# A change to a kernel

A Trainium2 kernel in raw Bass. Each change is traced through the code before it is run; then its result is given, and at the end why.

## The inputs

From the reference program:

~~~python
D_MODEL = 1024
BATCH = 1
SEQ = 128
DEPTH = 1
DEC_BATCH = 1
DEC_SEQ = 256
PAST_LEN = 128
GRID_W = 64
POOL_WIDTH = 512
POOL_GROUPS = 4
POOL_GROUP_DIM = POOL_WIDTH // POOL_GROUPS
POOL_WINDOWS = (2, 4, 8, 16)
MLSTM_HEADS = 4
MLSTM_HEAD_DIM = 128
MLSTM_WIDTH = MLSTM_HEADS * MLSTM_HEAD_DIM
MIX_WIDTH = POOL_WIDTH + MLSTM_WIDTH
N_DIR = 2
GATE_COLS = N_DIR * 2 * MLSTM_HEADS
IN_COLS = POOL_WIDTH + 4 * MLSTM_WIDTH + GATE_COLS
CHUNK = 64
N_EXPERTS = 64
TOP_K = 6
N_EXPERT_GROUPS = 8
TOPK_GROUPS = 4
EXPERT_DIM = 256
SHARED_DIM = 256
ROUTED_SCALE = 2.5
N_MOD = 6
EPS = 1e-6
kernel_name = "hybrid_pool_mlstm_moe_flow_step"
_drawn_inputs = setup_inputs
def setup_inputs(seed: int = 0) -> dict:
    key = jax.random.key(seed)
    ks = jax.random.split(key, 26)
    D = D_MODEL
    H, Dh = MLSTM_HEADS, MLSTM_HEAD_DIM
    def nrm(k, shape, s):
        return jax.random.normal(k, shape, jnp.float32) * s
    def gain(k):
        return 1.0 + nrm(k, (DEPTH, D), 0.05)
    b_i = nrm(ks[0], (DEPTH, N_DIR, 1, H), 0.1)
    b_f = 3.0 + 3.0 * jax.random.uniform(ks[1], (DEPTH, N_DIR, 1, H), jnp.float32)
    return {
        "x_prompt": nrm(ks[2], (BATCH, SEQ, D), 1.0),
        "x_sample": nrm(ks[3], (DEC_BATCH, DEC_SEQ, D), 1.0),
        "state_C": nrm(ks[4], (DEC_BATCH, DEPTH, N_DIR, H, Dh, Dh), 0.3),
        "state_n": nrm(ks[5], (DEC_BATCH, DEPTH, N_DIR, H, Dh), 0.3),
        "state_m": nrm(ks[6], (DEC_BATCH, DEPTH, N_DIR, H), 1.0),
        "c": nrm(ks[7], (DEC_BATCH, D), 1.0),
        "c_ctx": nrm(ks[8], (D,), 1.0),
        "w_ada": nrm(ks[9], (DEPTH, D, N_MOD * D), 0.5 * D ** -0.5),
        "b_ada": nrm(ks[10], (DEPTH, N_MOD * D), 0.1),
        "g_pre_mix": gain(ks[11]),
        "w_in": nrm(ks[12], (DEPTH, D, IN_COLS), D ** -0.5),
        "b_gate": jnp.concatenate([b_i, b_f], axis=2),
        "w_pool": nrm(ks[13], (DEPTH, POOL_GROUPS, POOL_GROUP_DIM, POOL_GROUP_DIM), POOL_GROUP_DIM ** -0.5),
        "pool_scale": 1.0 + nrm(ks[14], (DEPTH, POOL_WIDTH), 0.1),
        "w_out": nrm(ks[15], (DEPTH, MIX_WIDTH, D), MIX_WIDTH ** -0.5),
        "g_post_mix": gain(ks[16]),
        "g_pre_ffn": gain(ks[17]),
        "w_router": nrm(ks[18], (DEPTH, D, N_EXPERTS), D ** -0.5),
        "b_router": nrm(ks[19], (DEPTH, N_EXPERTS), 0.01),
        "w_expert_gu": nrm(ks[20], (DEPTH, N_EXPERTS, D, 2 * EXPERT_DIM), D ** -0.5),
        "w_expert_down": nrm(ks[21], (DEPTH, N_EXPERTS, EXPERT_DIM, D), EXPERT_DIM ** -0.5),
        "w_shared_gu": nrm(ks[22], (DEPTH, D, 2 * SHARED_DIM), D ** -0.5),
        "w_shared_down": nrm(ks[23], (DEPTH, SHARED_DIM, D), SHARED_DIM ** -0.5),
        "g_post_ffn": gain(ks[24]),
    }
def setup_inputs(seed=0):
    import zlib
    import numpy as np
    out = dict(_drawn_inputs(seed))
    spreads = {}
    factors = {'g_post_ffn': 4.048}
    for name, (base, spread) in spreads.items():
        noise = np.random.default_rng([zlib.crc32(name.encode()), seed]).standard_normal(out[name].shape)
        drawn = base * np.exp(spread * noise) if base else spread * noise
        out[name] = __import__('jax').numpy.asarray(drawn.astype(out[name].dtype))
    for name, factor in factors.items():
        out[name] = (out[name] * factor).astype(out[name].dtype)
    return out
~~~

## The kernel

This version passes the check below. Parts that the changes do not touch are left out, as marked.

~~~python
from contextlib import ExitStack
import numpy as np
import concourse.bass as bass
from concourse import mybir
P = 128
D = 1024
NC = D // P
T_CTX, T_LAT = 128, 256
T = T_CTX + T_LAT
NT = T // P
GRID_W = 64
WINDOWS = (2, 4, 8, 16)
H = 4
# ... lines 14 to 29 left out
FIXED = 4
TRIPLES = 6
# ... lines 32 to 43 left out
def plan():
    three = list(range(FIXED, FIXED + TRIPLES))
# ... lines 46 to 52 left out
    for _, name in where:
        if name == "3+1":
            groups.append([(three.pop(0), 3), (one.pop(0), 1)])
# ... lines 56 to 59 left out
    assert not three and not two and not one and len(groups) == FIXED // 2 + total
    out = []
    for g in groups:
        first, made = 0, []
        for r, n in g:
            assert n == blocks_of(r)
            made.append((r, first, n))
            first += n
        assert first == 4
# ... lines 69 to 104 left out
def box(n, w):
    m = np.zeros((n, n))
    for t in range(n):
        lo, hi = max(t - w // 2, 0), min(t + w - w // 2, n)
        m[t, lo:hi] = 1.0 / (hi - lo)
    return m
def pool_constants():
    c = np.zeros((P, len(WINDOWS), T_CTX + 2 * T_LAT), np.float32)
    for g, w in enumerate(WINDOWS):
        c[:, g, 0:T_CTX] = (box(T_CTX, w) - np.eye(T_CTX)).T
        lat = (np.kron(box(T_LAT // GRID_W, w), box(GRID_W, w)) - np.eye(T_LAT)).T
        c[:, g, T_CTX:] = lat.reshape(2, P, T_LAT).transpose(1, 0, 2).reshape(P, 2 * T_LAT)
# ... lines 117 to 120 left out
    def add(self, instruction):
        instruction.then_inc(self.semaphore, 1)
        self.count = self.count + 1
    def wait(self):
        self.engine.wait_ge(self.semaphore, self.count)
    def link(self, instruction):
        self.add(instruction)
        self.wait()
def build_layer(nc, t_in, t_out):
    with ExitStack() as ctx:
        cursor = [(nc.sbuf_base + 31) // 32 * 32]
        def at(name, shape, offset, dt=F32):
            return nc.alloc_sbuf_tensor_at(name, shape, dt, offset=offset)
# ... lines 134 to 143 left out
        def sem(name):
            return ctx.enter_context(nc.semaphore(name))
# ... lines 146 to 152 left out
        tT_lo = at("tT_lo", [P, NC, T], cursor[0], F32R)
        hT_at = cursor[0]
        hT = place("hT", [P, NC, T])
        w_hi = [at(f"w_hi{k}", [P, NC // 2, MW], tail[k], F32R) for k in range(2)]
        tT_hi = [at(f"tT_hi{k}", [P, NC // 2, T], tail[2 + k], F32R) for k in range(2)]
# ... lines 158 to 166 left out
        BC = region(24576)
        Z = region(49152)
# ... lines 169 to 176 left out
        xn = at("xn", [P, NT, D], BC)
        g_in = at("g_in", [36, T], BC)
        g_lf = at("g_lf", [36, T], BC + 1536)
        g_t = at("g_t", [36, T], BC + 3072)
        g_b = at("g_b", [36, T], BC + 4608)
        g_u = at("g_u", [36, T], BC + 6144)
        g_mx = at("g_mx", [36, T], BC + 7680)
# ... lines 184 to 191 stand in the diff
        w_pool = at("w_pool", [P, len(WINDOWS), P], BC + 21248)
        g_nat = at("g_nat", [36, 3, T], BC + 15104)
        bc = at("bc", [P, 6, D], BC)
        hgT = at("hgT", [P, NC, P], BC)
        y_hi = at("y_hi", [P, D], BC + 4096, F32R)
        y_lo = at("y_lo", [P, D], BC + 8192, F32R)
        sil = at("sil", [P, F], BC + 12288)
        act = at("act", [P, 2, P], BC + 13312)
        actT = at("actT", [P, 2, P], BC + 14336)
        onehot = [at("onehot0", [P, NT, P], BC + 15360, F32R), at("onehot1", [P, NT, P], BC + 16896, F32R)]
        onehotT = [at("onehotT0", [P, NT, P], BC + 18432, F32R), at("onehotT1", [P, NT, P], Z + 24576, F32R)]
        posm = at("posm", [P, NT, NE], BC + 19968)
        comb = at("comb", [P, NT, NE], BC + 20736)
        comb2 = at("comb2", [P, NT, NE, 2], BC + 21984, F32R)
        wsl = at("wsl", [P, 2], BC + 21536)
        rank0 = at("rank0", [P, N_OVER + 2], BC + 21568)
# ... lines 208 to 214 left out
        poolm = at("poolm", [P, len(WINDOWS), T_CTX + 2 * T_LAT], Z + 32832)
# ... lines 216 to 218 left out
        modT = at("modT", [P, 2, NC, 2], Z + 47584)
# ... lines 220 to 263 left out
        psum = ctx.enter_context(nc.psum_tensor("psum", [P, 8 * 512], F32))
        def bank(b, a=0, z=512):
            return psum[:, 512 * b + a:512 * b + z]
        x_in, ct_in, const_in = sem("x_in"), sem("ct_in"), sem("const_in")
        rows_in, gate_in, pool_in = sem("rows_in"), sem("gate_in"), sem("pool_in")
# ... lines 269 to 277 left out
        mod_a_ready, h1_act, h1_dve = sem("mod_a_ready"), sem("h1_act"), sem("h1_dve")
        wgp_ready, gates_done, z_done, z_act, z_dve = (
            sem("wgp_ready"), sem("gates_done"), sem("z_done"), sem("z_act"), sem("z_dve"))
        abs_ready, soft_ready, scans_ready, w_ready, nat_ready = (
            sem("abs_ready"), sem("soft_ready"), sem("scans_ready"), sem("w_ready"), sem("nat_ready"))
        gT_done, gT_ready, em_ready, ktok_done, ktok_ready = (
            sem("gT_done"), sem("gT_ready"), sem("em_ready"), sem("ktok_done"), sem("ktok_ready"))
        w_hi_ready, w_lo_ready, half_used = sem("w_hi_ready"), sem("w_lo_ready"), sem("half_used")
        th_ready, tl_ready, mhi_ready = sem("th_ready"), sem("tl_ready"), sem("mhi_ready")
# ... lines 287 to 315 left out
        def rows_to_dram(engine, m, first, end, semaphore):
            engine.dma_start(mod_dram[m, first:end, :].rearrange("i (j x) -> j i x", j=4), modrow[m:m + 97:32, first:end, :])\
                .then_inc(semaphore, 16)
        def row_from_dram(engine, dst, m, first, semaphore):
            engine.dma_start(dst, mod_dram[m:m + 1, first:first + 2, :].rearrange("m i x -> m (i x)").broadcast_to([P, D]))\
                .then_inc(semaphore, 16)
        w_ada = t_in["w_ada"][0].rearrange("(p c) n -> p c n", c=NC)
        w_in = t_in["w_in"][0].rearrange("(c p) n -> p c n", p=P)
        w_out = t_in["w_out"][0].rearrange("(c p) n -> p c n", p=P)
        w_sgu = t_in["w_shared_gu"][0].rearrange("(p c) n -> p c n", c=NC)
        w_sdn = t_in["w_shared_down"][0].rearrange("(p j) n -> p j n", j=2)
# ... lines 327 to 333 stand in the diff
        assert len(order) % SLOTS == 0 and chunk["s"] % SLOTS == SLOTS - 1
        def chunk_source(name):
            if name[0] == "a" and name != "a":
                i = int(name[1:])
                return w_ada[:, :, 512 * i:512 * (i + 1)]
            if name[0] == "w":
# ... lines 340 to 346 left out
        z_units = ([("q", i) for i in range(H)] + [("k", i) for i in range(H)] + [("v", i) for i in range(NT)]
                   + [("o", i) for i in range(NT)] + [("u", i) for i in range(NT)])
        by_act = [n for n, (w, _) in enumerate(z_units) if w in "qko"]
        by_dve = [n for n, (w, _) in enumerate(z_units) if w in "vu"]
        ends = {n: w for n, (w, _) in enumerate(z_units) if n + 1 == len(z_units) or z_units[n + 1][0] != w}
        def wait_chunk(engine, name):
            engine.wait_ge(gu_used[chunk[name] % SLOTS], chunk[name] // SLOTS + 1)
        def wait_unit(engine, n):
            if n in ends:
                wait_chunk(engine, ends[n])
# ... lines 357 to 367 stand in the diff
                if half == 0:
                    engine.wait_ge(half_used, k // 2)
                else:
                    wait_chunk(engine, w)
        def low(engine, k):
            w, half = SPLIT[k]
            s = chunk[w] % SLOTS
            cs = slice(4 * half, 4 * half + 4)
            engine.wait_ge(w_hi_ready, k + 1)
            engine.tensor_tensor(w_lo[s][:, cs, :], w_gu[s][:, cs, :], w_hi[half][:, :, :].bitcast(F32), ALU.subtract)\
                .then_inc(w_lo_ready, 1)
        def three(t, out, lhs, rhs, start, stop):
            t.matmul(out, lhs[0], rhs[0], start=start, stop=False)
            t.matmul(out, lhs[0], rhs[1], start=False, stop=False)
            return t.matmul(out, lhs[1], rhs[0], start=False, stop=stop)
        SH_BANK = [0, 2, 4]
        STEPS = 8
        def natural(d, tile):
            if d == 0:
                return slice(P * tile, P * tile + P)
            first = T_CTX - 1 if tile == 0 else T - 1 - P * (tile - 1)
            last = first - P
            return slice(first, last if last >= 0 else None, -1)
# ... lines 391 to 420 left out
        def _(sp):
# ... lines 422 to 424 left out
            for i, name in enumerate(order):
# ... lines 426 to 485 left out
        def _(a):
            own = Chain(a, act_own)
            a.wait_ge(zeroed, 1)
            for m, name in enumerate(("c_ctx", "c")):
# ... lines 490 to 495 left out
            for i in range(NT):
                own.link(a.activation(hT[:, 0:4, 0:D // 4], x[:, i, :].rearrange("p (a b) -> p a b", a=4), ACT.Square,
                                      accum_out=sum_sq[:, i:i + 1]))
            a.activation(sum_sq, sum_sq, ACT.Sqrt, bias=eps, scale=1.0 / D).then_inc(sq_ready, 1)
            def high(k):
                w, half = SPLIT[k]
                i = chunk[w]
                a.wait_ge(gu_in[i % SLOTS], 16 * (i // SLOTS + 1))
# ... lines 504 to 519 stand in the diff
            a.dma_start(c0n[:, :, 0:DH], t_in["state_C"][0, 0].rearrange("d h k v -> k (d h) v")).then_inc(state_in, 16)
            with nc.allow_non_contiguous_dma(reason="a few hundred single values"):
                a.dma_start(pool_scale, t_in["pool_scale"][0].rearrange("(g e) -> e g", e=P)).then_inc(pool_in, 16)
                a.dma_start(c0n[:, :, DH:DV].rearrange("p r o -> p (r o)"),
                            t_in["state_n"][0, 0].rearrange("d h k -> k (d h)")).then_inc(state_in, 16)
            a.dma_start(w_router[:, :, :], t_in["w_router"][0].rearrange("(p c) n -> p c n", c=NC)).then_inc(router_in, 16)
            a.dma_start(b_router[:, :], t_in["b_router"][0:1, :].broadcast_to([P, NE])).then_inc(router_in, 16)
            def z_evac(n):
                w, i = z_units[n]
                wait_unit(a, n)
                if w == "q":
                    a.activation(qT[:, i, :], bank(z_bank(n), 0, T), ACT.Copy).then_inc(z_act, 1)
                elif w == "k":
# ... lines 533 to 555 stand in the diff
                    .then_inc(grow2_in, 16)
            high(6)
            high(7)
            a.wait_ge(gT_ready, 1)
            a.activation(emT[:, :, :], gT[:, 1, :, :], ACT.Exp, scale=-1.0).then_inc(em_ready, 1)
            high(8)
            for n in range(11, 14):
                z_evac(n)
            high(9)
            high(10)
            high(11)
            a.wait_ge(ktok_done, 1)
            a.activation(k_tok[:, :], bank(0), ACT.Copy).then_inc(ktok_ready, 1)
            a.wait_ge(pool_in, 48)
            def pool_out(g):
                a.wait_ge(yp_done, g + 1)
                a.activation(hT[:, g, :], bank(4 + g % 2, 0, T), ACT.Copy, scale=pool_scale[:, g:g + 1])\
                    .then_inc(yp_ready, 1)
            for g in range(4):
# ... lines 575 to 577 left out
                a.activation(dT[g % 2][:, :], bank(2 + g % 2, 0, T), ACT.Copy).then_inc(dT_ready, 1)
# ... lines 579 to 585 left out
            a.activation(tT_hi[0][:, :, :], hT[:, 0:4, :], ACT.Copy).then_inc(th_ready, 1)
            def numerators(n):
# ... lines 588 to 592 left out
                for i in range(1, NT):
                    a.activation(nd[n % 2][:, i, :], bank(7, DV * (i - 1), DV * i), ACT.Copy,
                                 scale=gT[:, 2, i, row:row + 1]).then_inc(nd_ready, 1)
                a.activation(c0n[:, row, :], bank(7, 2 * DV, 3 * DV), ACT.Copy).then_inc(c_ready, 1)
            def exponentials(n):
# ... lines 598 to 601 left out
                a.activation(kw[n % 2][:, :], k_tok[:, DH * h:DH * (h + 1)], ACT.Copy,
                             scale=gT[:, 2, 0, row:row + 1]).then_inc(kw_ready, 1)
# ... lines 604 to 606 left out
                for b, (ks, qs) in enumerate(blocks(d)):
                    src = em[d][:, qs, :] if ks == qs else bank(4 + d, P * qs, P * qs + P)
                    ins = a.activation(e_t[n % 2][:, b, :], src, ACT.Exp, bias=gT[:, 0, ks, row:row + 1])
# ... lines 610 to 625 left out
            for m in range(2):
                for k, first in enumerate((4, 8, 6)):
                    row_from_dram(a, bc[:, 3 * m + k, :], m, first, bc_in[m])
            for i in range(NT):
                a.wait_ge(mT_done, i + 1)
                a.activation(tT_hi[1][:, :, P * i:P * i + P], bank(6 + i % 2).rearrange("p (h t) -> p h t", h=H), ACT.Copy)\
                    .then_inc(mhi_ready, 1)
            def norm_mix(i):
# ... lines 634 to 638 left out
                a.activation(sum_sq[:, i:i + 1], sum_sq[:, i:i + 1], ACT.Sqrt, bias=eps, scale=1.0 / D)\
                    .then_inc(msq, 1)
            def norm_x1(i):
                a.wait_ge(x1_ready, i + 1)
                own.link(a.activation(junk[:, :], x[:, i, :], ACT.Square, accum_out=sum_sq2[:, i:i + 1]))
                a.activation(sum_sq2[:, i:i + 1], sum_sq2[:, i:i + 1], ACT.Sqrt, bias=eps, scale=1.0 / D)\
                    .then_inc(xsq, 1)
            def high_part(i):
                a.wait_ge(hp_ready, i + 1)
                a.activation(h_hi[:, i, :], hp[:, :], ACT.Copy).then_inc(hi_ready, 1)
            def h2T_evac(i):
                for half in range(2):
                    a.wait_ge(h2T_done, 2 * i + half + 1)
                    a.activation(hT[:, 4 * half:4 * half + 4, P * i:P * i + P],
                                 bank(2 * i + half).rearrange("p (c t) -> p c t", c=4), ACT.Copy).then_inc(h2T_ready, 1)
# ... lines 654 to 661 left out
            high(12)
            high(13)
# ... lines 664 to 679 left out
            def actT_evac(count):
                a.wait_ge(aT_done, count)
                a.activation(actT[:, :, :], bank(7, 0, F).rearrange("p (j s) -> p j s", j=2), ACT.Copy)\
# ... lines 683 to 687 left out
            def hg_evac(p):
                for n in range(2):
                    a.wait_ge(gathered, p * 2 + (n + 1))
                    a.activation(hg[:, 512 * n:512 * n + 512], bank(n), ACT.Copy).then_inc(hg_ready, 1)
            def hgT_evac(p):
                for n in range(2):
                    a.wait_ge(hgT_done, p * 2 + (n + 1))
                    a.activation(hgT[:, 4 * n:4 * n + 4, :].rearrange("p c s -> p (c s)"), bank(n), ACT.Copy)\
                        .then_inc(hgT_ready, 1)
            def group(p, s_last, loads):
# ... lines 698 to 704 left out
                a.activation(y_hi[:, :], bank(3, 0, 1024), ACT.Copy).then_inc(yhi_ready, 1)
# ... lines 706 to 728 left out
            for i in range(NT):
# ... lines 730 to 732 left out
                a.activation(sum_sq[:, i:i + 1], sum_sq[:, i:i + 1], ACT.Sqrt, bias=eps, scale=1.0 / D)\
                    .then_inc(fsq, 1)
        @block.vector
        def _(v):
            own = Chain(v, dve_own)
            own.add(v.memset(scT[:, :, :], 0.0))
            own.add(v.memset(small[:, :], 0.0))
            own.wait()
# ... lines 741 to 747 stand in the diff
            own.link(v.reciprocal(rstd, sum_sq))
            for i in range(NT):
                v.tensor_scalar(xn[:, i, :], x[:, i, :], rstd[:, i:i + 1], None, ALU.mult).then_inc(xn_ready, 1)
# ... lines 751 to 787 stand in the diff
                    ins = v.tensor_scalar(dst[32:36, P * tile:P * tile + P],
                                          bank(0, 0, T)[64 * b + 32:64 * b + 36, natural(1, tile)],
                                          b_gate[32:36, b:b + 1], None, ALU.add)
                    own.add(ins)
            own.wait()
            v.scalar_tensor_tensor(g_t[:, :], g_lf[:, :], -1.0, g_lf[:, :], ALU.mult, ALU.max).then_inc(abs_ready, 1)
            own.link(v.tensor_scalar(g_lf[:, :], g_lf[:, :], 0.0, None, ALU.min))
            v.wait_ge(soft_ready, 1)
            own.link(v.tensor_tensor(g_lf[:, :], g_lf[:, :], g_t[:, :], ALU.subtract))
            SEG = ((0, T_CTX), (T_CTX, T))
            for lo, hi in SEG:
                own.add(v.tensor_tensor_scan(g_b[:, lo:hi], g_lf[:, lo:hi], g_lf[:, lo:hi], 0.0, ALU.add, ALU.bypass))
            own.wait()
            own.link(v.tensor_tensor(g_u[:, :], g_in[:, :], g_b[:, :], ALU.subtract))
            for (lo, hi), init in zip(SEG, (0.0, m0)):
                own.add(v.tensor_tensor_scan(g_mx[:, lo:hi], g_u[:, lo:hi], g_u[:, lo:hi], init, ALU.max, ALU.max))
            own.wait()
            own.add(v.tensor_scalar(g_lf[:, :], g_mx[:, :], -1.0, None, ALU.mult))
            own.wait()
            v.tensor_tensor(g_b[:, :], g_b[:, :], g_mx[:, :], ALU.add).then_inc(scans_ready, 1)
            v.wait_ge(scans_ready, 1)
            v.wait_ge(w_ready, 2)
            for n, rows in enumerate((g_u, g_b, g_t)):
# ... lines 811 to 817 stand in the diff
                v.tensor_copy(v1[:, z_units[n][1], :, 0:DH], bank(z_bank(n)).rearrange("p (h e) -> p h e", h=H))\
# ... lines 819 to 825 stand in the diff
            one_plus(8, 2).then_inc(mods_final, 1)
            for n in range(14, 17):
                wait_unit(v, n)
                v.tensor_copy(u_tok[:, z_units[n][1], :], bank(z_bank(n))).then_inc(z_dve, 1)
            def outputs(n):
                h, d = divmod(n, 2)
# ... lines 832 to 840 left out
                own.link(v.scalar_tensor_tensor(den, raw, -1.0, raw, ALU.mult, ALU.max))
                own.link(v.tensor_tensor(den, den, emT[:, :, row:row + 1].rearrange("p i o -> p (i o)"), ALU.max))
                own.link(v.reciprocal(rden, den))
                for i in range(NT):
                    dst = hsum[:, i, DH * h:DH * (h + 1)]
                    if d == 0:
                        ins = v.tensor_scalar(dst, t[:, i, 0:DH], rden[:, i:i + 1], None, ALU.mult)
                    else:
                        ins = v.scalar_tensor_tensor(dst, t[:, i, 0:DH], rden[:, i:i + 1], dst, ALU.mult, ALU.add)
# ... lines 850 to 862 left out
            def probabilities(n):
# ... lines 864 to 871 left out
                own.add(v.tensor_tensor(p_t[n % 2][:, 0:cut, :], e_t[n % 2][:, 0:cut, :],
                                        bank(sa, 0, P * cut).rearrange("p (b t) -> p b t", b=cut), ALU.mult))
                v.tensor_tensor(p_t[n % 2][:, cut:4, :], e_t[n % 2][:, cut:4, :],
                                rest.rearrange("p (b t) -> p b t", b=4 - cut), ALU.mult).then_inc(p_ready, 1)
# ... lines 876 to 885 left out
            for i in range(NT):
                v.tensor_tensor(hsum[:, i, :], hsum[:, i, :], o_tok[:, i, :], ALU.mult).then_inc(yml_ready, 1)
            for i in range(NT):
                v.wait_ge(mhi_ready, i + 1)
                v.tensor_tensor(tT_lo[:, 4:8, P * i:P * i + P], bank(6 + i % 2).rearrange("p (h t) -> p h t", h=H),
                                tT_hi[1][:, :, P * i:P * i + P].bitcast(F32), ALU.subtract).then_inc(mT_ready, 1)
            def bcast(k, i):
                return bc[:, k + 3 * (i > 0), :]
            def mix_normed(i):
# ... lines 895 to 899 left out
                v.scalar_tensor_tensor(tn[:, :], bank(2 * i, 0, 1024), rstd[:, i:i + 1], bcast(0, i), ALU.mult, ALU.mult)\
                    .then_inc(tn_ready, 1)
            def modulated(i):
# ... lines 903 to 908 left out
                own.link(v.scalar_tensor_tensor(hp[:, :], x[:, i, :], rstd2[:, i:i + 1], bcast(1, i), ALU.mult, ALU.mult))
# ... lines 910 to 913 left out
            def low_part(i):
                v.wait_ge(hi_ready, i + 1)
                v.tensor_tensor(h_lo[:, i, :], hp[:, :], h_hi[:, i, :].bitcast(F32), ALU.subtract)\
# ... lines 917 to 932 left out
            def sh_a(i):
# ... lines 934 to 936 left out
                v.tensor_tensor(act[:, :, :].rearrange("s j q -> s q j"), sil[:, :].rearrange("s (q j) -> s q j", j=2),
                                bank(SH_BANK[i], F, 2 * F).rearrange("s (q j) -> s q j", j=2), ALU.mult)\
# ... lines 939 to 961 left out
            own.link(v.tensor_scalar(gext[:, :, 0:NG], gsel, BIG, NEG, ALU.mult, ALU.add))
            for i in range(NT):
                own.add(v.tensor_tensor(ext[:, i, 0:NE].rearrange("p (g e) -> p g e", g=NG),
                                        biased[:, i, :].rearrange("p (g e) -> p g e", g=NG),
                                        gsel[:, i, :].unsqueeze(2).broadcast_to([P, NG, NE // NG]), ALU.mult))
# ... lines 967 to 992 left out
            v.tensor_tensor(modrow[:, 10:12, :], modrow[:, 10:12, :], grow[:, 0, :, :], ALU.mult).then_inc(grow2_ready, 1)
            own.link(v.tensor_tensor(comb[:, :, :], s_prob[:, :, :], emask[:, :, :], ALU.mult))
            own.link(v.tensor_reduce(wsum, comb[:, :, :], AX.X, ALU.add))
            own.link(v.reciprocal(wsum, wsum))
            for i in range(NT):
                own.add(v.tensor_scalar(comb[:, i, :], comb[:, i, :], wsum[:, i:i + 1], ROUTED_SCALE, ALU.mult, ALU.mult))
            own.wait()
            own.link(v.tensor_copy(comb2[:, :, :, 0], comb[:, :, :]))
            own.link(v.tensor_tensor(comb2[:, :, :, 1], comb[:, :, :], comb2[:, :, :, 0].bitcast(F32), ALU.subtract))
            v.wait_ge(pos_done, 1)
            ranks = bank(3, 0, NT * NE).rearrange("p (i e) -> p i e", i=NT)
            own.link(v.scalar_tensor_tensor(posm[:, :, :], ranks, 1.0, emask[:, :, :], ALU.add, ALU.mult))
            own.link(v.tensor_scalar(posm[:, :, :], posm[:, :, :], -1.0, None, ALU.add))
            counts = bank(3, NT * NE, NT * NE + NE)
            own.link(v.scalar_tensor_tensor(key[:, :], counts, float(NE), const[:, C_KEY:C_END], ALU.mult, ALU.add))
            own.link(v.tensor_tensor(own_key[:, :], key[0:NE, :], ident[0:NE, 0:NE], ALU.mult))
            own.link(v.tensor_reduce(items[0:NE, 0:1], own_key[:, :], AX.X, ALU.add))
            v.tensor_scalar(beaten[:, :], key[0:NE, :], items[0:NE, 0:1], None, ALU.is_lt).then_inc(beaten_ready, 1)
            def slots_of(e, par, column, first, width, after=None):
                own.add(v.tensor_copy(ident_w[:, :, P + 2 * column:P + 2 * column + 2],
                                      comb2[:, :, bass.ds(e, 1), :].rearrange("p i o w -> p i (o w)")))
                for i in range(NT):
                    dst = onehot[par][:, i, first:first + width]
# ... lines 1016 to 1022 left out
            def make_onehot(k):
                for column, (r, first, n) in enumerate(PLAN[k]):
                    e = r if r < FIXED else v.value_load(table_e[0:1, r:r + 1], min_val=0, max_val=NE - 1)
                    ins = slots_of(e, k % 2, column, BLOCK * first, BLOCK * n)
# ... lines 1027 to 1037 left out
            def onehot_T(p, par, parts):
# ... lines 1039 to 1041 left out
                for column, (first, end) in enumerate(parts):
                    q = slice(first, end)
# ... lines 1044 to 1055 left out
            own.link(v.scalar_tensor_tensor(ranked[:, :], ranks_of[0:NE, :], const[0:NE, C_INDEX:C_INDEX + 1],
                                            experts[0:NE, :], ALU.is_equal, ALU.mult))
            own.link(v.tensor_reduce(items[0:NE, 1:2], ranked[:, :], AX.X, ALU.add))
            v.tensor_scalar(diag_s[:, :], ident[0:NE, 0:NE], items[0:NE, 1:2], None, ALU.mult).then_inc(order_item_ready, 1)
# ... lines 1060 to 1063 left out
            own.link(v.tensor_scalar(alloc[:, :], ranks_of, float(FIRST_SINGLE), -float(BLOCK), ALU.is_ge, ALU.mult))
            own.link(v.tensor_scalar(part[:, :], ranks_of, float(FIXED + TRIPLES), float(BLOCK), ALU.is_lt, ALU.mult))
            own.link(v.tensor_tensor(alloc[:, :], alloc[:, :], part[:, :], ALU.add))
            own.link(v.tensor_scalar(part[:, :], ranks_of, float(FIXED), -float(BLOCK), ALU.is_lt, ALU.mult))
            own.link(v.scalar_tensor_tensor(alloc[:, :], alloc[:, :], float(CAP), part[:, :], ALU.add, ALU.add))
            own.link(v.tensor_tensor(part[:, :], counts, alloc[:, :], ALU.subtract))
# ... lines 1070 to 1076 left out
            own.link(v.scalar_tensor_tensor(mt, ix, const[:, C_RANK:C_RANK + 1], fl, ALU.is_equal, ALU.mult))
            own.link(v.tensor_tensor(match2[:, :, :], match[:, :, :],
                                     experts.unsqueeze(1).broadcast_to([P, ROUNDS, NE]), ALU.mult))
# ... lines 1080 to 1082 left out
            own.link(v.tensor_tensor(match2[:, :, :], match2[:, :, :], match[:, :, :], ALU.mult))
            own.link(v.tensor_reduce(items[:, 1:2], match2[:, :, :].rearrange("p r e -> p (r e)"), AX.X, ALU.add))
            own.link(v.tensor_scalar(items[:, 1:2], items[:, 1:2], FAR, None, ALU.add))
            own.add(v.tensor_scalar(diag_e[:, :], ident[:, 0:N_OVER + 2], items[:, 0:1], None, ALU.mult))
            v.tensor_scalar(diag_r[:, :], ident[:, 0:N_OVER + 2], items[:, 1:2], None, ALU.mult).then_inc(item_ready, 1)
            f_first(2)
            def group_output(p, par):
# ... lines 1090 to 1092 left out
                v.scalar_tensor_tensor(act[:, :, :].rearrange("s j q -> s q j"), sil[:, :].rearrange("s (q j) -> s q j", j=2),
                                       wsl[:, par:par + 1], bank(2, F, 2 * F).rearrange("s (q j) -> s q j", j=2),
                                       ALU.mult, ALU.mult).then_inc(a_ready, 1)
                f_add(p)
            def low_y(p):
                v.wait_ge(yhi_ready, p + 1)
                v.wait_ge(y_ready, p + 1)
                v.tensor_tensor(y_lo[:, :], bank(3, 0, 1024), y_hi[:, :].bitcast(F32), ALU.subtract).then_inc(y_ready, 1)
# ... lines 1101 to 1112 left out
            def over_count():
                own.link(v.tensor_scalar(match[0:1, 0, 0:OVER_PAIRS], const[0:1, C_IOTA:C_IOTA + OVER_PAIRS], 2.0,
                                         index[0:1, ROUNDS - 1, NE - 1:NE], ALU.mult, ALU.is_lt))
# ... lines 1116 to 1118 left out
                own.link(v.tensor_tensor(items[0:1, 3:4], items[0:1, 3:4], items[0:1, 4:5], ALU.subtract))
# ... lines 1120 to 1164 left out
            def gated(i):
                v.wait_ge(fsq, i + 1)
                own.link(v.tensor_tensor(hg[:, :], bank(2 * i, 0, 1024),
                                         gate_rows[:, min(i, 1), :], ALU.mult))
            def result(i):
                own.link(v.reciprocal(rstd[:, i:i + 1], sum_sq[:, i:i + 1]))
                v.scalar_tensor_tensor(x[:, i, :], hg[:, :], rstd[:, i:i + 1], x[:, i, :],
                                       ALU.mult, ALU.add)\
# ... lines 1173 to 1178 left out
        def _(g):
            g.wait_ge(zeroed, 2)
            ada_rows = t_in["b_ada"][0].rearrange("(i j x) -> j i x", i=12, j=4)
            for m in range(2):
                g.dma_start(modrow[m:m + 97:32, :, :], ada_rows).then_inc(rows_in, 16)
                for n, name in enumerate(("g_pre_mix", "g_post_mix", "g_pre_ffn")):
                    g.dma_start(grow[m:m + 97:32, n, :, :], t_in[name][0].rearrange("(i j x) -> j i x", i=2, j=4))\
                        .then_inc(rows_in, 16)
            g.dma_start(wgs[:, :, :], w_in[:, :, 5 * MW:5 * MW + 16]).then_inc(gate_in, 16)
            with nc.allow_non_contiguous_dma(reason="a few single gate and state values"):
                for d in range(2):
                    g.dma_start(b_gate[32 * d:32 * d + H, :], t_in["b_gate"][0, d].rearrange("g h -> h g"))\
# ... lines 1191 to 1200 stand in the diff
            g.wait_ge(hp_ready, NT)
            g.memset(y_hi[:, :].bitcast(F32), 0.0).then_inc(zeroed, 1)
            g.memset(y_lo[:, :].bitcast(F32), 0.0).then_inc(zeroed, 1)
            g.wait_ge(mods_final, 2)
            for i in range(NT):
                g.tensor_copy(ident_w[:, i, 0:P], ident).then_inc(zeroed, 1)
# ... lines 1207 to 1218 left out
        def _(t):
            def ada(i):
                n = chunk[f"a{i}"]
                s = n % SLOTS
                if i == 0:
                    t.wait_ge(sc_ready, 1)
                t.wait_ge(gu_in[s], 16 * (n // SLOTS + 1))
# ... lines 1226 to 1231 stand in the diff
                                       scT[:, c, :], w_gu[s][:, c, P * j:P * j + P],
                                       start=(c == 0), stop=(c == NC - 1), tile_position=(0, 32 * j))
                ins.then_inc(gu_used[s], 1)
            ada(0)
            ada(1)
            t.wait_ge(const_in, 16)
            for i in range(NT):
                t.wait_ge(xn_ready, i + 1)
                for c in range(NC):
                    ins = t.transpose(psum[:, T * c + P * i:T * c + P * i + P], xn[:, i, P * c:P * c + P], ident)
            ada(2)
            ada(3)
            t.wait_ge(mod_a_ready, 1)
            for i in range(4):
# ... lines 1246 to 1265 stand in the diff
                        if half == 0 and prior is not None:
                            if prior in by_act:
                                t.wait_ge(z_act, by_act.index(prior) + 1)
                            else:
# ... lines 1270 to 1275 stand in the diff
                                            (tT_hi[half][:, j, :], tT_lo[:, c, :]), c == 0, c == NC - 1)
                            else:
                                cols = slice(P * i, P * (i + 1))
                                ins = three(t, bank(z_bank(n)), (tT_hi[half][:, j, cols], tT_lo[:, c, cols]),
                                            (w_hi[half][:, j, :], w_lo[s][:, c, :]), c == 0, c == NC - 1)
                        if half:
                            ins.then_inc(gu_used[s] if n in ends else z_done, 1)
                    if half == 0:
                        ins.then_inc(half_used, 1)
# ... lines 1285 to 1295 stand in the diff
                    for a_ in range(3):
                        for tile in range(NT):
                            col = T + 24 * a_ + 8 * tile
                            ins = t.matmul(bank(1, col, col + 2 * H), g_nat[:, a_, P * tile:P * tile + P],
# ... lines 1300 to 1307 stand in the diff
                ins = t.transpose(bank(0, DH * h, DH * (h + 1)), kT[:, h, 0:P], ident)
            ins.then_inc(ktok_done, 1)
            t.wait_ge(pool_in, 48)
            t.wait_ge(z_act, 11)
            t.wait_ge(z_dve, 6)
            def differences(g):
                if g >= 2:
                    t.wait_ge(dT_ready, g - 1)
                cols = slice(P * g, P * g + P)
                b = bank(2 + g % 2, 0, T)
                t.matmul(b[:, 0:T_CTX], u_tok[:, 0, cols], poolm[:, g, 0:T_CTX], start=True, stop=True)
                for k in range(2):
                    ins = t.matmul(b[:, T_CTX:T], u_tok[:, 1 + k, cols],
                                   poolm[:, g, T_CTX + T_LAT * k:T_CTX + T_LAT * (k + 1)], start=(k == 0), stop=(k == 1))
# ... lines 1322 to 1342 left out
            def minus_maxima(n):
# ... lines 1344 to 1346 left out
                q = slice(32 * d, 32 * d + H)
# ... lines 1348 to 1362 left out
            def wo_step(n, half, i):
                s = chunk[f"w{n}"] % SLOTS
                for j in range(4):
                    c = 4 * half + j
                    cols = slice(P * i, P * (i + 1))
                    ins = three(t, bank(2 * i + n), (tT_hi[half][:, j, cols], tT_lo[:, c, cols]),
                                (w_hi[half][:, j, :], w_lo[s][:, c, :]), c == 0, c == NC - 1)
                if half == 0 and i == NT - 1:
                    ins.then_inc(half_used, 1)
                elif half == 1 and i == NT - 1:
                    ins.then_inc(gu_used[s], 1)
# ... lines 1374 to 1380 stand in the diff
            for i in range(NT):
                t.wait_ge(yml_ready, i + 1)
                if i == 0:
                    t.wait_ge(unit_ready, 2 * H)
                    t.wait_ge(c_ready, 2 * H)
                if i == 2:
# ... lines 1387 to 1391 left out
            for step in range(3 * NT):
# ... lines 1393 to 1395 left out
                if i == 0:
                    t.wait_ge(w_lo_ready, SPLIT.index((f"w{n}", half)) + 1)
# ... lines 1398 to 1405 left out
            def sh_gu(i):
                t.wait_ge(gu_in[s_sh], 16 * PRE)
                for c in range(NC):
                    if c % 4 == 0:
                        t.wait_ge(h2T_ready, 2 * i + c // 4 + 1)
                    ins = t.matmul(bank(SH_BANK[i]), hT[:, c, P * i:P * i + P], w_gu[s_sh][:, c, :],
# ... lines 1412 to 1429 left out
            ada(10)
            ada(11)
# ... lines 1432 to 1439 left out
            for i in range(NT):
                for c in range(NC):
                    ins = t.matmul(bank(6, NE * i, NE * (i + 1)), hT[:, c, P * i:P * i + P], w_router[:, c, :],
# ... lines 1443 to 1491 left out
            def tiles_of(group_slots, width):
                made = []
                for s, first, end in group_slots:
                    for col in range(first, end, width):
                        made.append((s, slice(col, col + width), col + width == end))
# ... lines 1497 to 1609 left out
_OUTS = [(1, T_CTX, D), (1, T_LAT, D), (1, 1, 2, H, DH, DH), (1, 1, 2, H, DH), (1, 1, 2, H)]
def kernel(**inputs):
# ... lines 1612 to 1621 left out
    t_out = [nc.dram_tensor(f"out_{i}", shape, F32, kind="ExternalOutput").ap() for i, shape in enumerate(_OUTS)]
# ... lines 1623 to 1625 left out
~~~

## The check

Each version is built for the chip and then run in the instruction-level simulator with its race detector on. The run must end, and the outputs must be finite and agree with the reference within bounds. A version can fail by a data race, a semaphore race, a deadlock, NaN or inf, wrong values, a read of memory that it has not written, or a refusal by the build. The simulator fills memory that was never written with NaN and refuses most reads of bytes that still belong to an earlier tile.

## Change 1, to the kernel above

~~~diff
--- before.py
+++ after.py
@@ -184,8 +184,9 @@
         em = [at("em0", [P, NT, P], BC), at("em1", [P, NT, P], BC + 9280)]
         nd = [at("nd0", [P, NT, DV], BC + 6144), at("nd1", [P, NT, DV], BC + 7712)]
         kw = [at("kw0", [P, DH], BC + 10816), at("kw1", [P, DH], BC + 11328)]
-        wgp = at("wgp", [P, NC, 100], BC + 12288)
-        wgs = at("wgs", [P, NC, 16], BC + 15488)
+        wg_hi = at("wg_hi", [P, NC, P], BC + 12288, F32R)
+        wg_lo = at("wg_lo", [P, NC, P], BC + 16384, F32R)
+        wgs = at("wgs", [P, NC, 16], BC + 20480)
         e_t = [at("e0", [P, 4, P], BC + 15104), at("e1", [P, 4, P], BC + 17152)]
         p_t = [at("p0", [P, 4, P], BC + 19200), at("p1", [P, 4, P], BC + 21248)]
         dT = [at("dT0", [P, T], BC + 15104), at("dT1", [P, T], BC + 17152)]
@@ -327,7 +328,7 @@
         w_egu = t_in["w_expert_gu"][0].rearrange("e (p c) n -> e p c n", c=NC)
         w_edn = t_in["w_expert_down"][0].rearrange("e (p j) n -> e p j n", j=2)
         COL = {"u": 0, "q": MW, "k": 2 * MW, "v": 3 * MW, "o": 4 * MW}
-        order = ["a0", "a1", "a2", "a3", "q", "a4", "a5", "k", "a6", "a7", "v", "a8", "a9", "o", "u",
+        order = ["a0", "a1", "a2", "a3", "q", "a4", "a5", "k", "v", "a6", "a7", "o", "u", "a8", "a9",
                  "w0", "w1", "a10", "a11", "s"]
         chunk = {name: i for i, name in enumerate(order)}
         PRE = len(order) // SLOTS
@@ -357,11 +358,13 @@
             else:
                 engine.wait_ge(z_done, n + 1 - sum(m < n for m in ends))
         def z_bank(n):
-            return 2 + z_units[n][1]
+            w, i = z_units[n]
+            return (1, 2, 6, 7)[i] if w == "q" else 2 + i
         def before(n):
-            same = [m for m in range(n) if z_units[m][1] == z_units[n][1]]
+            same = [m for m in range(n) if z_bank(m) == z_bank(n)]
             return same[-1] if same else None
         SPLIT = [(w, half) for w in ("q", "k", "v", "o", "u", "w0", "w1") for half in range(2)]
+        PARTS = ((0, 2), (2, 4), (4, 8))
         def half_free(engine, k):
             if k >= 2:
                 w, half = SPLIT[k - 2]
@@ -504,16 +507,18 @@
                 half_free(a, k)
                 a.activation(w_hi[half][:, :, :], w_gu[i % SLOTS][:, 4 * half:4 * half + 4, :], ACT.Copy)\
                     .then_inc(w_hi_ready, 1)
+            high(0)
             a.wait_ge(modT_ready, 1)
             for c in range(NC // 2, NC):
                 for m, (lo, hi) in enumerate(((0, T_CTX), (T_CTX, T))):
                     a.activation(hT[:, c, lo:hi], psum[:, T * c + lo:T * c + hi], ACT.Identity,
                                  bias=modT[:, 0, c, m:m + 1], scale=modT[:, 1, c, m:m + 1]).then_inc(h1_act, 1)
-            high(0)
-            a.wait_ge(h1_dve, NC)
-            a.activation(tT_hi[0][:, :, :], hT[:, 0:4, :], ACT.Copy).then_inc(th_ready, 1)
-            a.wait_ge(h1_act, NC)
-            a.activation(tT_hi[1][:, :, :], hT[:, 4:8, :], ACT.Copy).then_inc(th_ready, 1)
+            for first, end in PARTS:
+                if first < 4:
+                    a.wait_ge(h1_dve, 2 * end)
+                else:
+                    a.wait_ge(h1_act, NC)
+                a.activation(tT_hi[first // 4][:, first % 4:end - 4 * (first // 4), :], hT[:, first:end, :], ACT.Copy)                    .then_inc(th_ready, 1)
             high(1)
             a.dma_start(poolm[:, :, :].rearrange("p g n -> p (g n)"), t_in["pool_constants"]).then_inc(pool_in, 16)
             a.dma_start(w_pool[:, :, :], t_in["w_pool"][0].rearrange("g c e -> c g e")).then_inc(pool_in, 16)
@@ -533,23 +538,23 @@
                     a.activation(kT[:, i, :], bank(z_bank(n), 0, T), ACT.Copy, scale=DH ** -0.5).then_inc(z_act, 1)
                 else:
                     a.activation(o_tok[:, i, :], bank(z_bank(n)), ACT.Sigmoid).then_inc(z_act, 1)
-            a.wait_ge(abs_ready, 1)
-            own.link(a.activation(g_t[:, :], g_t[:, :], ACT.Exp, scale=-1.0))
-            a.activation(g_t[:, :], g_t[:, :], ACT.Ln, bias=1.0).then_inc(soft_ready, 1)
             high(2)
             for n in range(4):
                 z_evac(n)
             high(3)
+            a.wait_ge(abs_ready, 1)
+            own.link(a.activation(g_t[:, :], g_t[:, :], ACT.Exp, scale=-1.0))
+            a.activation(g_t[:, :], g_t[:, :], ACT.Ln, bias=1.0).then_inc(soft_ready, 1)
+            high(4)
+            for n in range(4, 8):
+                z_evac(n)
+            high(5)
             a.wait_ge(scans_ready, 1)
             a.activation(g_t[:, 0:T_CTX], g_u[:, 0:T_CTX], ACT.Exp, bias=g_lf[:, T_CTX - 1:T_CTX]).then_inc(w_ready, 1)
             a.activation(g_t[:, T_CTX:T], g_lf[:, T_CTX:T], ACT.Exp, bias=m0).then_inc(w_ready, 1)
             for d in range(2):
                 a.dma_start(t_out[4][0, 0, d].rearrange("(h o) -> h o", o=1),
                             g_b[32 * d:32 * d + H, T_CTX - 1:T_CTX]).then_inc(m_out, 16)
-            high(4)
-            for n in range(4, 8):
-                z_evac(n)
-            high(5)
             a.wait_ge(mod_a_ready, 1)
             for m in range(2):
                 a.dma_start(grow[m:m + 97:32, 0, :, :], t_in["g_post_ffn"][0].rearrange("(i j x) -> j i x", i=2, j=4))\
@@ -741,7 +746,8 @@
             v.memset(eps, EPS).then_inc(zeroed, 1)
             own.add(v.memset(modrow[:, :, :], 0.0))
             v.memset(grow[:, :, :, :], 0.0).then_inc(zeroed, 1)
-            own.add(v.memset(wgp[:, :, :], 0.0))
+            own.add(v.memset(wg_hi[:, :, :].bitcast(F32), 0.0))
+            own.add(v.memset(wg_lo[:, :, :].bitcast(F32), 0.0))
             own.add(v.memset(v1[:, :, :, DH:DV], 1.0))
             own.wait()
             v.wait_ge(sq_ready, 1)
@@ -751,37 +757,39 @@
             def ada_evac(i):
                 if i == 0:
                     v.wait_ge(rows_in, 16 * 8)
-                wait_chunk(v, f"a{max(i, 3)}")
+                wait_chunk(v, f"a{max(i, 2 + i % 2)}")
                 b = 6 + i % 2
                 v.tensor_tensor(modrow[:, i, :], bank(b, P * (i % 4), P * (i % 4) + P), modrow[:, i, :], ALU.add)\
                     .then_inc(mod_ready, 1)
             def one_plus(i, g):
                 return v.scalar_tensor_tensor(modrow[:, i:i + 2, :], modrow[:, i:i + 2, :], 1.0, grow[:, g, :, :],
                                               ALU.add, ALU.mult)
-            for i in range(4):
+            v.wait_ge(gate_in, 16 * 5)
+            for d in range(2):
+                for g in range(2):
+                    here = slice(64 * g + 32 * d, 64 * g + 32 * d + H)
+                    there = slice(8 * d + 4 * g, 8 * d + 4 * g + H)
+                    own.link(v.tensor_copy(wg_hi[:, :, here], wgs[:, :, there]))
+                    v.tensor_tensor(wg_lo[:, :, here], wgs[:, :, there], wg_hi[:, :, here].bitcast(F32), ALU.subtract)\
+                        .then_inc(wgp_ready, 1)
+            for i in (0, 2, 1, 3):
                 ada_evac(i)
             v.wait_ge(mod_ready, 4)
             one_plus(2, 0).then_inc(mod_a_ready, 1)
-            v.wait_ge(gate_in, 16 * 5)
-            for d in range(2):
-                for g in range(2):
-                    v.tensor_copy(wgp[:, :, 64 * g + 32 * d:64 * g + 32 * d + H], wgs[:, :, 8 * d + 4 * g:8 * d + 4 * g + H])\
-                        .then_inc(wgp_ready, 1)
             v.wait_ge(modT_done, 1)
             v.tensor_copy(modT[:, :, :, :].rearrange("p a c m -> p (a c m)"), bank(6, P, P + 32)).then_inc(modT_ready, 1)
             v.wait_ge(modT_ready, 1)
-            for c in range(NC // 2):
-                for m, (lo, hi) in enumerate(((0, T_CTX), (T_CTX, T))):
-                    v.tensor_scalar(hT[:, c, lo:hi], psum[:, T * c + lo:T * c + hi], modT[:, 1, c, m:m + 1],
-                                    modT[:, 0, c, m:m + 1], ALU.mult, ALU.add).then_inc(h1_dve, 1)
-            low(v, 0)
             for half in range(2):
                 cs = slice(4 * half, 4 * half + 4)
-                v.wait_ge(gates_done, half + 1)
-                v.wait_ge(th_ready, half + 1)
+                for c in range(4 * half, 4 * half + 4):
+                    for m, (lo, hi) in enumerate(((0, T_CTX), (T_CTX, T))):
+                        v.tensor_scalar(hT[:, c, lo:hi], psum[:, T * c + lo:T * c + hi], modT[:, 1, c, m:m + 1],
+                                        modT[:, 0, c, m:m + 1], ALU.mult, ALU.add).then_inc(h1_dve, 1)
+                v.wait_ge(h1_dve, NC * (half + 1))
+                v.wait_ge(h1_act, NC * (half + 1))
                 v.tensor_tensor(tT_lo[:, cs, :], hT[:, cs, :], tT_hi[half][:, :, :].bitcast(F32), ALU.subtract)\
                     .then_inc(tl_ready, 1)
-            v.wait_ge(gates_done, 2)
+            v.wait_ge(gates_done, 1)
             for b, dst in enumerate((g_in, g_lf)):
                 own.add(v.tensor_scalar(dst[0:32, :], bank(0, 0, T)[64 * b:64 * b + 32, :], b_gate[0:32, b:b + 1], None, ALU.add))
                 for tile in range(NT):
@@ -811,7 +819,7 @@
                 v.tensor_copy(g_nat[0:32, n, :], rows[0:32, :]).then_inc(nat_ready, 1)
                 v.tensor_copy(g_nat[32:36, n, 0:T_CTX], rows[32:36, natural(1, 0)]).then_inc(nat_ready, 1)
                 v.tensor_copy(g_nat[32:36, n, T_CTX:T], rows[32:36, T - 1:T_CTX - 1:-1]).then_inc(nat_ready, 1)
-            for i in range(4, 8):
+            for i in range(4, 6):
                 ada_evac(i)
             for n in range(8, 11):
                 wait_unit(v, n)
@@ -819,7 +827,7 @@
                     .then_inc(z_dve, 1)
             v.wait_ge(gT_done, 1)
             v.tensor_copy(gT[:, :, :, :].rearrange("p a i r -> p (a i r)"), bank(1, T, T + 72)).then_inc(gT_ready, 1)
-            for i in range(8, 10):
+            for i in range(6, 10):
                 ada_evac(i)
             v.wait_ge(mod_ready, 10)
             v.tensor_tensor(modrow[:, 4:6, :], modrow[:, 4:6, :], grow[:, 1, :, :], ALU.mult).then_inc(mods_final, 1)
@@ -1191,10 +1199,9 @@
                         .then_inc(gate_in, 16)
                     g.dma_start(m0[32 * d:32 * d + H, :], t_in["state_m"][0, 0, d].rearrange("(h o) -> h o", o=1))\
                         .then_inc(gate_in, 16)
-            g.wait_ge(w_lo_ready, 1)
-            for k in range(1, 12):
+            for k in range(12):
                 low(g, k)
-            g.wait_ge(th_ready, 3)
+            g.wait_ge(th_ready, len(PARTS) + 1)
             g.tensor_tensor(tT_lo[:, 0:4, :], hT[:, 0:4, :], tT_hi[0][:, :, :].bitcast(F32), ALU.subtract).then_inc(tl_ready, 1)
             low(g, 12)
             low(g, 13)
@@ -1226,6 +1233,7 @@
                 b = 6 + i % 2
                 if i >= 4:
                     t.wait_ge(mod_ready, max(i - 1, 4))
+                    t.wait_ge(z_act, min(i - 1, 4))
                 for c in range(NC):
                     for j in range(4):
                         ins = t.matmul(bank(b, P * (i % 4), P * (i % 4) + P)[32 * j:32 * j + 32, :],
@@ -1246,20 +1254,13 @@
                 ins = t.matmul(bank(6, P + 8 * i, P + 8 * i + 8), modrow[:, i, :],
                                ident.rearrange("p (j r) -> p j r", j=4)[:, :, 0:2], start=True, stop=True)
             ins.then_inc(modT_done, 1)
-            t.wait_ge(wgp_ready, 4)
-            t.wait_ge(h1_act, NC)
-            t.wait_ge(h1_dve, NC)
-            for c in range(NC):
-                ins = t.matmul(bank(0, 0, T)[0:100, :], wgp[:, c, :], hT[:, c, :], start=(c == 0), stop=(c == NC - 1))
-                if c % 4 == 3:
-                    ins.then_inc(gates_done, 1)
             def z_chunk(w):
                 units = [n for n, (name, _) in enumerate(z_units) if name == w]
                 s = chunk[w] % SLOTS
                 for half in range(2):
                     t.wait_ge(w_lo_ready, SPLIT.index((w, half)) + 1)
                     if w == "q":
-                        t.wait_ge(tl_ready, half + 1)
+                        t.wait_ge(tl_ready, 1 if half == 0 else len(PARTS))
                     for n in units:
                         i = z_units[n][1]
                         prior = before(n)
@@ -1270,6 +1271,8 @@
                                 t.wait_ge(z_dve, by_dve.index(prior) + 1)
                         for j in range(4):
                             c = 4 * half + j
+                            if n == 0 and c == PARTS[1][0]:
+                                t.wait_ge(tl_ready, 2)
                             if w in "qk":
                                 cols = slice(DH * i, DH * (i + 1))
                                 ins = three(t, bank(z_bank(n), 0, T), (w_hi[half][:, j, cols], w_lo[s][:, c, cols]),
@@ -1285,11 +1288,16 @@
             for w in "qkvou":
                 z_chunk(w)
                 if w == "q":
+                    t.wait_ge(wgp_ready, 4)
+                    for c in range(NC):
+                        ins = three(t, bank(0, 0, T), (wg_hi[:, c, :], wg_lo[:, c, :]),
+                                    (tT_hi[c // 4][:, c % 4, :], tT_lo[:, c, :]), c == 0, c == NC - 1)
+                    ins.then_inc(gates_done, 1)
                     ada(4)
                     ada(5)
-                if w == "k":
-                    ada(6)
-                    ada(7)
+                if w == "o":
+                    ada(8)
+                    ada(9)
                 if w == "v":
                     t.wait_ge(w_ready, 2)
                     t.wait_ge(nat_ready, 9)
@@ -1300,8 +1308,8 @@
                                            ident[0:36, 0:64].rearrange("p (d r) -> p d r", d=2)[:, :, 0:H],
                                            start=True, stop=True)
                     ins.then_inc(gT_done, 1)
-                    ada(8)
-                    ada(9)
+                    ada(6)
+                    ada(7)
             t.wait_ge(z_act, 8)
             t.wait_ge(abs_ready, 1)
             for h in range(H):
@@ -1374,7 +1382,7 @@
                 elif half == 1 and n == 1:
                     ins.then_inc(wo_done, 1)
             t.wait_ge(w_lo_ready, SPLIT.index(("w0", 0)) + 1)
-            t.wait_ge(tl_ready, 3)
+            t.wait_ge(tl_ready, len(PARTS) + 1)
             t.wait_ge(p_ready, 2 * H)
             for i in range(NT):
                 wo_step(0, 0, i)
~~~

### Trace

1. The hunks, in order.
- Buffers: `wgp` goes. `wg_hi` and `wg_lo` ([P, 8, 128], F32R) come at BC+12288 and BC+16384, and `wgs` moves to BC+20480.
- `order`: `v` moves before `a6`; `a8`, `a9` move after `u`.
- `z_bank`: q units use banks 1, 2, 6, 7; the others keep 2+i. `before` compares banks. `PARTS` = (0,2), (2,4), (4,8) is new.
- ScalarE: `high(0)` moves up, the `tT_hi` copies run over `PARTS` (three `th_ready`), and gate work moves after q, with scan work after k.
- VectorE: memsets of `wg_hi`/`wg_lo`; `ada_evac` waits; the gate split moves up; the h1/`tl_ready` loop is rewritten; `gates_done` waits for 1; the evacuation ranges shift.
- GpSimd: `low` runs for k = 0..11, and `th_ready` is waited to 4.
- TensorE: a `z_act` wait in `ada`, gates after q through `three`, `tl_ready` waits of 1, 2, 3 and later 4, and moved `ada` calls.

2. Space. `wg_hi` takes 8*128*4 = 4096 bytes, BC+12288..16384. `wg_lo` takes BC+16384..20480, and `wgs` 512 bytes to 20992. `xn` ends at 12288 and `w_pool` starts at 21248. `g_nat` (15104..19712) overlaps both new tiles, but its writes come after VectorE's `v.wait_ge(gates_done, 1)`, which follows the last gate matmul. No clash.

3. Gate split. `here` for d, g starts at 0, 64, 32, 96, four columns each. Each `tensor_copy` is followed by a wait through `own.link`, and then the subtraction increments `wgp_ready`: 4 in all, matching TensorE's wait. The memsets cover the other columns and `own.wait()` follows them. Every byte is written before it is read.

4. `ada_evac` for i in (0, 2, 1, 3): the waits are a2, a2, a3, a3. Banks 6 and 7 split by parity. While VectorE reads bank 6, TensorE writes bank 7 at most; matmuls complete in program order, so a2's increment covers a0. TensorE's next bank 6 write waits for `mod_a_ready`. Closed.

5. Load order. `SLOTS` is left out. TensorE uses a8 and a9 before `u`, though `u` loads first. With 4 slots, u (12), a8 (13), a9 (14) take slots 0, 1, 2 after v (8), a6 (9), a7 (10), all used earlier. With 5, their predecessors are k (7), v (8), a6 (9), also used. The swap alone blocks nothing.

6. Banks. n=4 (k0, bank 2) has prior n=1; n=5 (bank 3) has none and rests on h1's reads being over, which depends on the `tl_ready` waits. `ada(4)` waits `z_act` 3 before bank 6 and `ada(5)` waits 4 before bank 7; q2 and q3 are evacuated by then.

7. The h1 handover. ScalarE runs `for c in range(NC // 2, NC)` with two segments, so `h1_act` reaches 8 there. It then copies part (0,2) after `a.wait_ge(h1_dve, 2 * end)` = 4, part (2,4) after 8, and part (4,8) after `h1_act` 8. VectorE, half 0, writes hT chunks 0..3 (`h1_dve` 8), waits `h1_dve` 8 and `h1_act` 8, and then issues `v.tensor_tensor(tT_lo[:, cs, :], hT[:, cs, :], tT_hi[half]...)`.
Does anything make that subtraction wait for ScalarE's copy? The removed lines were `gates_done` and `v.wait_ge(th_ready, half + 1)`. The new waits name only h1 semaphores; none names `th_ready`.
ScalarE's copies stand after the very instruction that brings `h1_act` to 8, so this wait says nothing about them. VectorE therefore reads `tT_hi[0]` chunks 0..3 with no order against ScalarE's write of the same bytes.

8. Aliasing. `tT_lo` is placed at `cursor[0]`, and `hT` is placed next from the same cursor, so they share bytes. The subtraction also overwrites hT chunks 0..3 while ScalarE may still be reading them: part (2,4) starts only at `h1_dve` 8, about when VectorE becomes free to go. The engines are independent processors with their own streams, joined only by semaphores, as the Trainium skill's architecture overview states. That gives two unordered pairs, on `tT_hi[0]` and on hT.

9. Half 1. The loop `for c in range(4 * half, 4 * half + 4)` makes VectorE write hT chunks 4..7 too, the chunks that ScalarE already writes. VectorE's `h1_act` 8 wait orders the two writes, but not ScalarE's part (4,8) read of hT against VectorE's rewrite. That is a third unordered pair.
Then `v.wait_ge(h1_act, NC * (half + 1))` asks for 16. The printed ScalarE loop gives 4*2 = 8, and no other printed line increments `h1_act`. VectorE would stop there.

10. `tl_ready` counts. VectorE increments it once per half, 2 at most, and GpSimd adds one after `th_ready` 4. TensorE's q half 1 waits for `len(PARTS)` = 3. The fourth `th_ready` stands after ScalarE's z evacuations, which need q finished. That is a cycle even if step 9's wait passed. The last `t.wait_ge(tl_ready, 4)` could see only 3. The counts fit a loop over `PARTS`, which VectorE's code is not.

11. Remaining places. `low` k=0 on GpSimd waits `w_hi_ready` 1 and writes `w_lo`; its operands are in SBUF, legal. `high(0)` before `modT_ready` waits on its chunk load; what else lies at `tail[0]` is left out. Gates in bank 0 come after q half 1, so they are never reached.

12. Ranking. The accesses of steps 7 and 8 start as soon as `h1_dve` and `h1_act` reach 8, before VectorE comes to the wait for 16. Their lack of order holds on every schedule. The stall on `h1_act` 16 and the `tl_ready` cycle are also certain but come later. If the subtraction reads early it would also see unwritten `tT_hi` bytes, a symptom of the same missing order. The forecast is that the race detector reports ScalarE against VectorE on `tT_hi[0]` or the shared hT/`tT_lo` bytes; a hang is the next most likely report.

Verdict before the run: it fails with a data race (chance of passing: 2 in 100).

### Result

The version failed with a data race.

~~~text
RaceCondition: Single-core race (core 0)
READ(tT_hi0_66) without proper synchronization with prior op WRITE(tT_hi0_66) which is Activation instruction #18, but this READ is only synchronized with Activation instructions through #17.
Prior Instruction I-1761 : ACT Activation wait:S[h1_dve]>=4 out=[dt.float32r@tT_hi0_66_set:[[1536, 128], [1, 768]]] in=[dt.float32@hT_63_set:[[3072, 128], [1, 768]], 0, 1, 0] func=ActivationFunctionType.Copy  update:S[th_ready]++1
Current Instruction I-2679 : DVE TensorTensor wait:S[h1_act]>=8 out=[dt.float32r@tT_lo_62_set:[[3072, 128], [1, 1536]]] in=[dt.float32@hT_63_set:[[3072, 128], [1, 1536]], dt.float32@tT_hi0_66_set:[[1536, 128], [1, 1536]]] op=AluOpType.subtract  update:S[tl_ready]++1
~~~

## Trying a fix

Step 7 found this. ACT #18, on `h1_dve` 4, writes `tT_hi[0]` chunks 0..1 (768 elements). The DVE read covers 1536 elements and waits only for `h1_act` 8, which reaches ACT #17. The repair walks `PARTS` behind `th_ready`, which also cures steps 8 to 10.

~~~diff
--- before.py
+++ after.py
@@ -780,13 +780,13 @@
             v.tensor_copy(modT[:, :, :, :].rearrange("p a c m -> p (a c m)"), bank(6, P, P + 32)).then_inc(modT_ready, 1)
             v.wait_ge(modT_ready, 1)
-            for half in range(2):
-                cs = slice(4 * half, 4 * half + 4)
-                for c in range(4 * half, 4 * half + 4):
-                    for m, (lo, hi) in enumerate(((0, T_CTX), (T_CTX, T))):
-                        v.tensor_scalar(hT[:, c, lo:hi], psum[:, T * c + lo:T * c + hi], modT[:, 1, c, m:m + 1],
-                                        modT[:, 0, c, m:m + 1], ALU.mult, ALU.add).then_inc(h1_dve, 1)
-                v.wait_ge(h1_dve, NC * (half + 1))
-                v.wait_ge(h1_act, NC * (half + 1))
-                v.tensor_tensor(tT_lo[:, cs, :], hT[:, cs, :], tT_hi[half][:, :, :].bitcast(F32), ALU.subtract)\
+            for c in range(NC // 2):
+                for m, (lo, hi) in enumerate(((0, T_CTX), (T_CTX, T))):
+                    v.tensor_scalar(hT[:, c, lo:hi], psum[:, T * c + lo:T * c + hi], modT[:, 1, c, m:m + 1],
+                                    modT[:, 0, c, m:m + 1], ALU.mult, ALU.add).then_inc(h1_dve, 1)
+            v.wait_ge(h1_dve, NC)
+            for n, (first, end) in enumerate(PARTS):
+                v.wait_ge(th_ready, n + 1)
+                v.tensor_tensor(tT_lo[:, first:end, :], hT[:, first:end, :],
+                                tT_hi[first // 4][:, first % 4:end - 4 * (first // 4), :].bitcast(F32), ALU.subtract)\
                     .then_inc(tl_ready, 1)
             v.wait_ge(gates_done, 1)
~~~

Each subtraction now follows the ScalarE copy of the same chunks, so overwriting hT there is safe. `h1_dve` ends at 8 and `tl_ready` at 3, then 4 with GpSimd. The wait for `h1_dve` 8 finishes VectorE's PSUM reads before q writes banks 1 and 2. Banks 3 to 5 rest on the `tl_ready` waits. The main risk is the moved `high(0)` or `low(g, 0)` meeting a left-out tile. Chance of passing: 83 in 100.

The patched version passed the check.

The run confirms that the check passes with the three subtractions behind `th_ready`; the patched version was not run on a chip. The patch cures the fault and keeps `PARTS`. The run does not show that its `h1_dve` 8 wait is needed. "waits only for `h1_act` 8" is too narrow: VectorE also waits for `h1_dve` 8, but its own increments raise that. The printed code shows no further place to mend.

## Why change 1 failed

A wait orders only the work that stands before the increments it counts. This follows from the code, and the message applies it. Before the change, `v.wait_ge(th_ready, half + 1)` protected these lines, because the copy itself raises that semaphore. A chip would be harmed: the Trainium skill's architecture overview says that engines synchronize only through semaphores and calls unsynced access to the same memory a real hazard.

The trace in hindsight. Step 7 decided it: no new wait of VectorE names `th_ready`, and `h1_act` 8 precedes the copies.

Recounted: `h1_act` reaches 4*2 = 8; in the failing version VectorE's code raises `tl_ready` 2 times, though the wait for 16 stops it after the first, and with GpSimd's 1 the total could be 3 at most.

The failing run settles the `tT_hi[0]` pair and that it is reported before any hang. Steps 8, 9 and 10 (the `hT` overlap, the wait for 16, the `tl_ready` cycle) were not shown by a run of their own. The patched version has none of these faults: each `tT_lo` write over the bytes that `hT` likely shares comes after the `th_ready` count of the copy that reads them, VectorE's h1 loop fills only `hT` chunks 0 to 3, the wait for 16 is gone, and three parts give `tl_ready` 3, with GpSimd's making 4.

Step 8 rested on the left-out `place`, step 5 on the left-out `SLOTS`. The pass also shows that the risk forecast for the moved `high(0)` and `low(g, 0)` did not come about in the check.

To carry over. When a change replaces the wait in front of a cross-engine read, check that the awaited count can be reached only after the write of those bytes has completed, through the increment of the writing instruction itself, of a later compute instruction that completes after it, of an explicit drain behind it, or through a chain of waits, and recount the increments against each wait when the producer is split into parts.
